# A change to a kernel

A Trainium2 kernel in raw Bass. Each change is traced through the code before it is run; then its result is given, and at the end why.

## The inputs

From the reference program:

~~~python
D_MODEL = 1024
BATCH = 1
SEQ = 256
DEPTH = 1
MIX_WIDTH = D_MODEL
CONV_CH = MIX_WIDTH // 2
RWKV_CH = MIX_WIDTH - CONV_CH
RWKV_HEAD = 64
RWKV_HEADS = RWKV_CH // RWKV_HEAD
CONV_WIDTH = 31
LORA_W = 64
LORA_A = 64
LORA_G = 128
RWKV_PROJ = 3 * RWKV_CH + LORA_W + LORA_A + LORA_G
IN_PROJ = 2 * CONV_CH + RWKV_PROJ
RWKV_SPLITS = [RWKV_CH, 2 * RWKV_CH, 3 * RWKV_CH, 3 * RWKV_CH + LORA_W, 3 * RWKV_CH + LORA_W + LORA_A]
PEER_HEADS = 8
PEER_NKEYS = 128
PEER_EXPERTS = PEER_NKEYS * PEER_NKEYS
PEER_DQ = 256
PEER_TOPK = 16
PEER_CHUNK = 128
RMS_EPS = 1e-6
LN_EPS = 1e-5
GN_EPS = 64e-5
F32 = jnp.float32
HEAD_DIM = 128
DSA_HEADS = 4
MOBA_HEADS = 4
IDX_HEADS = 8
IDX_DIM = 64
DSA_TOPK_MAX = 256
MOBA_BLOCK = 256
MOBA_TOPK = 3
D_FF = -(-8 * D_MODEL // 768) * 256
ROPE_THETA = 10000.0
EPS = 1e-6
NEG = -1e30
DSA_Q_BLOCK = 128
MOBA_Q_BLOCK = 32
DSA_W = DSA_HEADS * HEAD_DIM
MOBA_W = MOBA_HEADS * HEAD_DIM
IN_W = sum(IN_SIZES)
N_MOD = 6
def setup_inputs(seed=0):
    out = dict(first_inputs(seed))
    for name, value in second_inputs(seed + 1).items():
        if name != "x":
            out[name + "_2"] = value
    return out
def setup_inputs(seed=0):
    import zlib
    import numpy as np
    out = dict(_drawn_inputs(seed))
    spreads = {}
    factors = {'norm_mix_g': 4.509,
     'conv_dw_b': 5.268,
     'conv_ln_w': 6.759,
     'conv_ln_b': 6.914,
     'rwkv_w2': 2.905,
     'rwkv_a0': 4.147,
     'rwkv_k_k': 3.416,
     'rwkv_k_a': 3.591,
     'rwkv_gn_w': 7.424,
     'rwkv_gn_b': 7.369,
     'norm_ffn_g': 8.0,
     'g_mix_norm_2': 5.077,
     'g_ffn_norm_2': 4.07,
     'g_q_dsa_2': 8.0,
     'g_k_dsa_2': 8.0,
     'g_q_moba_2': 8.0,
     'g_k_moba_2': 8.0}
    for name, (base, spread) in spreads.items():
        noise = np.random.default_rng([zlib.crc32(name.encode()), seed]).standard_normal(out[name].shape)
        drawn = base * np.exp(spread * noise) if base else spread * noise
        out[name] = __import__('jax').numpy.asarray(drawn.astype(out[name].dtype))
    for name, factor in factors.items():
        out[name] = (out[name] * factor).astype(out[name].dtype)
    return out
~~~

## The kernel

This version passes the check below. Parts that the changes do not touch are left out, as marked.

~~~python
from contextlib import ExitStack
import numpy as np
import concourse.bass as bass
from concourse import mybir
ALU = mybir.AluOpType
ACT = mybir.ActivationFunctionType
F32 = mybir.dt.float32
U32 = mybir.dt.uint32
F32R = mybir.dt.float32r
AX_X = mybir.AxisListType.X
P = 128
D = 1024
KT = D // P
T = 256
TT = T // P
CH = 512
CT = CH // P
TAPS = 31
NPROJ = 14
C = 64
NC = T // C
HEADS, NKEYS, TOPK = 8, 128, 16
NSEL = HEADS * TOPK
# ... lines 24 to 30 left out
RING = 4
SLOT = KT * 512
GRING = 8
# ... lines 34 to 39 left out
for _name, _w in VECS:
# ... lines 41 to 46 left out
for _name, _w in CONSTS:
    CCOL[_name] = (_n, _w)
    _n += _w
# ... lines 50 to 61 stand in the diff
        o, w = CCOL[name]
        c[:, o:o + w] = a
    r = np.arange(P)[:, None] % C
# ... lines 65 to 95 left out
def build(nc, xT_in, vecs_in, consts_in, slots_in, experts_in, out):
    with ExitStack() as ctx:
        def sb(name, shape, dt=F32):
            return ctx.enter_context(nc.sbuf_tensor(name, shape, dt))
        def sem(name):
            return ctx.enter_context(nc.semaphore(name))
        psum = [ctx.enter_context(nc.psum_tensor(f"bank{i}", [P, 512], F32)) for i in range(8)]
# ... lines 103 to 105 left out
        uT = sb("uT", [P, KT, T])
        mixT = sb("mixT", [P, KT, T])
        vec = sb("vec", [P, NVEC])
        con = sb("con", [P, NCONST])
        mod1 = sb("mod1", [P, 48])
        mod2 = sb("mod2", [P, 48])
        gain = sb("gain", [P, 4, KT])
        csil = sb("csil", [P, 2, KT, 32])
        rstd = sb("rstd", [P, T])
        epsc = sb("epsc", [P, 4])
        ARENA = 28300
        arena_at = -(-nc.sbuf_base // 32) * 32
        arena = sb("arena", [P, ARENA])
# ... lines 119 to 130 left out
        def cst(name):
            o, w = CCOL[name]
            return con[:, o:o + w]
        def vcol(name, j=0, n=1):
            return vec[:, VCOL[name] + j:VCOL[name] + j + n]
        ident, ones, bones = cst("ident"), cst("ones"), cst("bones")
        slot_loaded = [sem(f"slot_loaded{i}") for i in range(RING)]
        slot_used = [sem(f"slot_used{i}") for i in range(RING)]
        def slot(n, width=512, kts=KT, rounded=False):
            return (ring_r if rounded else ring)[:, n % RING, 0:kts * width].rearrange("p (k n) -> p k n", k=kts)
        def wait_slot(eng, n):
            eng.wait_ge(slot_loaded[n % RING], 16 * (n // RING + 1))
        def free_slot(ins, n):
            ins.then_inc(slot_used[n % RING], 1)
        def load_slots(eng, first, last):
            for n in range(first, min(last, NSLOTS)):
                if n >= RING:
                    eng.wait_ge(slot_used[n % RING], n // RING)
                eng.dma_start(ring[:, n % RING, :], slots_in[n]).then_inc(slot_loaded[n % RING], 16)
        def after(name, part=None):
            o, w = SLOTS[name]
            return o + (w if part is None else part) + RING
# ... lines 153 to 161 left out
        seq_v, seq_a, seq_g = sem("seq_v"), sem("seq_a"), sem("seq_g")
        chains = {}
        def chain(key, eng, s):
            if key not in chains:
                chains[key] = Chain(eng, s)
            chains[key].eng = eng
            return chains[key]
# ... lines 169 to 189 stand in the diff
        def act_mod_row(act, q):
            act.wait_ge(gv_row, q + 1)
# ... lines 192 to 198 stand in the diff
                if q > first:
                    pe_mod_cols(pe, q - 1)
            pe_mod_cols(pe, last - 1)
        c_ready, c_zero, in_ready = sem("c_ready"), sem("c_zero"), sem("in_ready")
        with nc.Block() as block:
            @block.sync
            def _(sp):
                sp.dma_start(vec[:], vecs_in).then_inc(in_ready, 16)
                load_slots(sp, 0, 2)
                sp.dma_start(con[:], consts_in).then_inc(in_ready, 16)
                sp.dma_start(xT[:], xT_in).then_inc(in_ready, 16)
# ... lines 210 to 219 left out
            def _(pe):
                pe.wait_ge(c_ready, 2)
                pe_mod(pe, 0, 4)
# ... lines 223 to 230 left out
                v(dve.tensor_tensor(mod1[:, 0:16], psum[7][:, 0:16], vcol("ada_b", 0, 16), ALU.add))
# ... lines 232 to 282 left out
            def _(act):
                act_squares(act, lambda k: None)
            @block.tensor
            def _(pe):
                pe_sum_squares(pe)
# ... lines 288 to 328 left out
            def dve_lo(self, dve, i):
                if i < len(self.pieces):
                    dve.wait_ge(split_hi, self.base + i + 1)
                    dve.tensor_tensor(self.weights(i, True), self.weights(i), self.hi[:, i % self.buffers],
                                      ALU.subtract).then_inc(split_lo, 1)
# ... lines 334 to 354 left out
        LEAD = 3
# ... lines 356 to 361 left out
        win = Split([(SLOTS["w_in"][0] + s, 512, col, i) for i, (s, col) in enumerate(w_in_tiles[:SPLIT])],
                    KT, uT, 10496, in_mm)
        with nc.Block() as block:
            @block.sync
            def _(sp):
                load_slots(sp, after("ada"), after("ada2"))
            @block.gpsimd
            def _(pool):
                pool.memset(pB[:, :, 0:1], 0.0).then_inc(in_zero, 1)
                pool.memset(ypad[:, :, 0:TAPS - 1], 0.0).then_inc(in_zero, 1)
# ... lines 372 to 457 left out
        B0 = 8960
# ... lines 459 to 474 left out
        with nc.Block() as block:
            @block.sync
            def _(sp):
                load_slots(sp, after("ada2"), after("ada3"))
# ... lines 479 to 578 left out
            def _(pe):
                n = SLOTS["lora"][0]
                wait_slot(pe, n)
                lora = ring[:, n % RING, :]
                pe.wait_ge(rw["th"], 1)
                pe.wait_ge(rw["sg"], 1)
                def col(ct):
# ... lines 586 to 622 left out
        def bdm(at):
            return area(at, CT, P)
        names = ["Po", "Q", "QT", "N", "RB", "RK", "tb", "tk"]
        mat = {n: bdm(i * 512) for i, n in enumerate(names)}
# ... lines 627 to 635 stand in the diff
        sq = area(512, NC, CT, C)
        rc_mm, rc_ev, rc_zero, rc_half, rc_sum, rc_var, rc_sd = (sem(f"rc_{x}") for x in ("mm", "ev", "zero", "half", "sum", "var", "sd"))
        def two(bank, n=P):
            return psum[bank][:, 0:2 * n].rearrange("p (c x) -> p c x", c=2)
        class Steps:
            (G1, G3, G2, TV, P2, M2, TB, TK, L1R, L1W, L2R, L2W, L3R, L3W, RN, Q_, QT_, Z_, Q2T, Y_, U_, S_,
             Y) = range(23)
            COUNT = 2 * 23
        S = Steps
        NEEDS = {S.P2: S.G3, S.M2: S.G3, S.L1R: S.M2, S.L1W: S.M2, S.L2R: S.L1W, S.L2W: S.L1W, S.L3R: S.L2W,
# ... lines 646 to 648 left out
        with nc.Block() as block:
            @block.gpsimd
            def _(pool):
# ... lines 652 to 656 left out
                for a in (RP[0][:, :, 0, :], WM[0][:, :, 0, :], RP[1][:, :, 1, :], WM[1][:, :, 1, :]):
                    g(pool.memset(a[0:64, :, C:P], 0.0))
# ... lines 659 to 675 stand in the diff
                            for j in range(2):
                                for i, (l, r_) in enumerate(terms):
# ... lines 678 to 714 left out
                    products(S.Y_, [(m("Po"), part(RP[0], 0))])
                    products(S.U_, [(part(RP[1], 0), lambda ct: Rn[:, ct, :])], C)
# ... lines 717 to 730 stand in the diff
                for c in range(NC):
# ... lines 732 to 738 stand in the diff
                        s = H[head]
                        return dve.tensor_tensor(dst[s, tiles(h), head * C:head * C + C], two(bank, width)[s, :, off:off + C],
                                                 cst(mask)[s].unsqueeze(1).to_broadcast([64, 2, C]), ALU.mult)
                    def last(ins):
                        ins.then_inc(rc_ev, 1)
                    def copy(k, dst):
                        for h in HALVES:
                            last(dve.tensor_copy(dst[:, tiles(h)], two(begin(k, h))))
# ... lines 747 to 811 left out
                bc = [P, NC * CT, C]
# ... lines 813 to 827 left out
                for c in range(NC):
                    dve.wait_ge(rc_mm, NC * S.COUNT + c + 1)
# ... lines 830 to 833 left out
                dve.wait_ge(rc_ev, NC * (S.COUNT + 2))
                for ct in range(CT):
                    v(dve.tensor_scalar(yT[:, ct, :], yT[:, ct, :], vcol("rwkv_gn_w", ct), vcol("rwkv_gn_b", ct),
# ... lines 837 to 848 stand in the diff
                           squares=True):
            mm, ev = sem(tag + "_mm"), sem(tag + "_ev")
            s0 = SLOTS[name][0]
            sp3 = Split([(s0 + s, width, col, i) for i, (s, col) in enumerate(tiles)], kts, rhs, at, mm, buffers,
                        x_split)
            with nc.Block() as block:
                @block.sync
                def _(sp):
                    load_slots(sp, *load)
                @block.tensor
                def _(pe):
                    for i in range(len(tiles)):
                        sp3.pe_products(pe, i, psum[i][:, 0:T], wait_x=not x_split).then_inc(mm, 1)
# ... lines 862 to 864 left out
                def _(act):
# ... lines 866 to 870 left out
                    for i in range(len(tiles)):
                        sp3.act_hi(act, i + LEAD)
                        if squares:
                            act.wait_ge(ev, i + 1)
                            act.activation(uT[:, i, :], xT[:, i, :], ACT.Square).then_inc(nm_sq, 1)
                @block.vector
                def _(dve):
# ... lines 878 to 882 left out
                    for i, (s, _) in enumerate(tiles):
                        sp3.dve_lo(dve, i + LEAD)
                        dve.wait_ge(mm, i + 1)
                        dve.scalar_tensor_tensor(xT[:, i, :], psum[i][:, 0:T], gates[:, i:i + 1], xT[:, i, :],
                                                 ALU.mult, ALU.add).then_inc(ev, 1)
# ... lines 888 to 978 stand in the diff
                            if op is not ops[0]:
                                dve.wait_ge(tk_ready, count[0] - n + 1)
                            op(j).then_inc(tk_ready, 1)
                            count[0] += 1
                    dve.wait_ge(tk_ready, count[0])
                def top16(src, wrk, vals, inds, n):
                    lanes([lambda j: dve.max(vals(j)[:, 0:8], src(j)),
                           lambda j: dve.max_index(inds(j)[:, 0:8], vals(j)[:, 0:8], src(j)),
# ... lines 987 to 1131 stand in the diff
                for tt in range(TT):
                    for h in range(2):
                        act.copy(ptok[:, tt, 512 * h:512 * h + 512], psum[2 * tt + h][:, :]).then_inc(px_ev, 1)
                act_squares(act, lambda k: act.wait_ge(px_out, k + 1))
            @block.tensor
            def _(pe):
                pe.wait_ge(px_ev, 2 * TT)
# ... lines 1139 to 1147 left out
            def _(dve):
                for k in range(KT):
                    dve.wait_ge(px_mm, k // 2 + 1)
                    dve.scalar_tensor_tensor(xT[:, k, :], psum[4 + k // 2][:, (k % 2) * T:(k % 2 + 1) * T],
                                             mod1[:, 40 + k:41 + k], xT[:, k, :], ALU.mult, ALU.add).then_inc(px_out, 1)
# ... lines 1153 to 1156 left out
            def _(act):
                act.wait_ge(nm_ms, norms[0] + 1)
                inverse_root(act, rstd[:], psum[0][:, 0:T], 1.0 / D, epsc[:, 0:1], nm_rstd,
                             2 * norms[0] + 1).then_inc(nm_rstd, 1)
                act_squares(act, lambda k: act.wait_ge(nm_n, KT * norms[0] + k + 1))
            @block.vector
            def _(dve):
                dve.wait_ge(nm_rstd, 2 * norms[0] + 2)
                for k in range(KT):
                    dve.scalar_tensor_tensor(xT[:, k, :], xT[:, k, :], vcol("final_g", k), rstd[:],
                                             ALU.mult, ALU.mult).then_inc(nm_n, 1)
            @block.tensor
            def _(pe):
                norms[0] += 1
                pe_sum_squares(pe)
# ... lines 1172 to 1179 left out
        def item(kind, s, col, dst, func=ACT.Copy, scale=1.0):
# ... lines 1181 to 1191 left out
        i2_mm, i2_ev = sem("i2_mm"), sem("i2_ev")
        i2_feat = [n for n, it in enumerate(items) if it[0] == "feat"]
        wi2 = Split([(SLOTS["w_in2"][0] + items[n][1], 512, items[n][2], n) for n in i2_feat], KT, uT, 11552, i2_mm)
# ... lines 1195 to 1201 stand in the diff
                for n, (kind, s, col, *_) in enumerate(items):
                    if n == 0 or items[n - 1][1] != s:
                        wait_slot(pe, s0 + s)
# ... lines 1205 to 1207 left out
                    if kind == "feat":
                        wi2.pe_products(pe, i2_feat.index(n), bank[:, 0:T]).then_inc(i2_mm, 1)
# ... lines 1210 to 1221 left out
            def _(act):
                s0 = SLOTS["w_in2"][0]
# ... lines 1224 to 1233 left out
            def _(dve):
                mix2_norm.dve(dve, wi2)
                for i in range(LEAD, len(i2_feat)):
                    wi2.dve_lo(dve, i)
# ... lines 1238 to 1261 left out
                    act.sem_inc(slot_used[(SLOTS["gates"][0] + n // 4) % RING], 1)
# ... lines 1263 to 1397 left out
        at = {x: sem("at_" + x) for x in ("s", "sm", "max", "exp", "rec", "p", "t", "pT", "o", "oT")}
# ... lines 1399 to 1403 left out
            def _(sp):
                load_slots(sp, after("w_in2"), after("gates"))
# ... lines 1406 to 1486 left out
            def _(sp):
                load_slots(sp, after("gates"), after("w_br"))
            @block.tensor
            def _(pe):
                for n in range(16):
                    if n >= 8:
                        pe.wait_ge(br_ev, n - 7)
                    wbr.pe_products(pe, n, psum[n % 8][:, 0:T], 4 * (n // 8)).then_inc(br_mm, 1)
            @block.scalar
            def _(act):
                wbr.act_start(act)
                for n in range(LEAD, 16):
                    wbr.act_hi(act, n)
# ... lines 1500 to 1528 left out
            def _(sp):
                load_slots(sp, after("w_out2"), after("w_gu"))
# ... lines 1531 to 1578 left out
        out_done = sem("out_done")
        with nc.Block() as block:
            @block.sync
            def _(sp):
                sp.dma_start(out, xT[:]).then_inc(out_done, 16)
                sp.wait_ge(out_done, 16)
STOP = None
def kernel(**inputs):
    import concourse.bacc as bacc
    from concourse.bass_utils import run_bass_kernel_spmd
    w = {k: np.asarray(v) for k, v in inputs.items()}
# ... lines 1590 to 1596 stand in the diff
    def fill(name, a, width=512):
        s0, n = SLOTS[name]
# ... lines 1599 to 1605 left out
    tiles(SLOTS["w_in"][0] + 5, np.concatenate([wi, np.zeros((D, 256), np.float32)], axis=1))
    s = SLOTS["lora"][0]
    slots[s, 0:64, 0:CH] = w["rwkv_w2"][0]
    slots[s, 64:128, 0:CH] = w["rwkv_a2"][0]
    slots[s, :, CH:2 * CH] = w["rwkv_g2"][0]
# ... lines 1611 to 1617 stand in the diff
        tiles(s + j, wi[:, j * 512:(j + 1) * 512])
    tiles(s + 4, np.concatenate([wi[:, 2048:2120], np.zeros((D, 440), np.float32)], axis=1))
# ... lines 1620 to 1632 left out
    experts = np.concatenate([w["peer_u"][0], w["peer_v"][0]], axis=1)
# ... lines 1634 to 1643 left out
~~~

## The check

Each version is built for the chip and then run in the instruction-level simulator with its race detector on. The run must end, and the outputs must be finite and agree with the reference within bounds. A version can fail by a data race, a semaphore race, a deadlock, NaN or inf, wrong values, a read of memory that it has not written, or a refusal by the build. The simulator fills memory that was never written with NaN and refuses most reads of bytes that still belong to an earlier tile. The race detector takes semaphore waits and drains, with what follows from them, as order. Queue order serves between TensorE's matmuls and transposes, except in the row-tile case below; on another engine it does not order a compute instruction's write after an earlier compute instruction's read, whatever the distance. It also counts as data races, when nothing orders them, two engines on one PSUM bank and 32-partition quadrant, reads included; two matmuls from different row tiles of one tiling mode into one bank and quadrant; and two Pool instructions in which different Q7 cores both read or both write the same 16 partitions, the cores being counted from each operand's start partition. A wait on an engine's compute instruction covers its earlier compute instructions. Most reads of SBUF or PSUM bytes last written under another tensor's name are refused, padding included.

## Change 1, to the kernel above

~~~diff
--- before.py
+++ after.py
@@ -50,12 +50,13 @@
 NCONST = _n
 SLOTS = {}
 _n = 0
-for _name, _w in [("ada", 4), ("w_in", 6), ("ada2", 2), ("lora", 1), ("ada3", 6), ("w_out", 2), ("w_q", 4),
-                  ("keys", 1), ("mod2", 12),
+for _name, _w in [("ada", 4), ("w_in", 6), ("ada2", 2), ("lora", 1), ("ada3", 6), ("mod2", 12), ("w_out", 2),
+                  ("w_q", 4),
                   ("w_in2", 10), ("rope", 1), ("gates", 2), ("w_br", 2), ("w_out2", 2), ("w_gu", 11), ("w_down", 8)]:
     SLOTS[_name] = (_n, _w)
     _n += _w
 NSLOTS = _n
+KEYS_AT = NSLOTS
 def shape_constants():
     c = np.zeros((P, NCONST), np.float32)
     def put(name, a):
@@ -169,21 +170,26 @@
         GV = [(0, SLOTS[n][0] + i) for n in ("ada", "ada2", "ada3") for i in range(SLOTS[n][1])]
         GV += [(1, SLOTS["mod2"][0] + i) for i in range(12)]
         gv_row, gv_out, gv_col = sem("gv_row"), sem("gv_out"), sem("gv_col")
+        mod1_read = sem("mod1_read")
         mrow = area(ARENA - 512, 512)
+        def row_bank(q):
+            return 6 if 12 <= q < 18 else 5 + q % 2
         def pe_mod_row(pe, q):
             which, n = GV[q]
             wait_slot(pe, n)
-            if q >= 2:
+            if 13 <= q < 18:
+                pe.wait_ge(gv_out, q)
+            elif q >= 2:
                 pe.wait_ge(gv_out, q - 1)
             for k in range(KT):
                 g = 32 * (k % 4)
-                ins = pe.matmul(psum[5 + q % 2][g:g + 32, :], csil[:, which, k, :], slot(n)[:, k, :],
+                ins = pe.matmul(psum[row_bank(q)][g:g + 32, :], csil[:, which, k, :], slot(n)[:, k, :],
                                 start=(k < 4), stop=(k >= 4))
             ins.then_inc(gv_row, 1)
         def pe_mod_cols(pe, q):
             pe.wait_ge(gv_out, q + 1)
             for m in range(4):
-                col = 4 * (q % 12) + m
+                col = 4 * q + m
                 ins = pe.matmul(psum[7][:, col:col + 1], mrow[:, m * P:(m + 1) * P], ones[:, 0:1],
                                 start=True, stop=True)
             ins.then_inc(gv_col, 1)
@@ -192,7 +198,7 @@
             act.sem_inc(slot_used[GV[q][1] % RING], 1)
             if q:
                 act.wait_ge(gv_col, q)
-            act.copy(mrow, psum[5 + q % 2][:, :]).then_inc(gv_out, 1)
+            act.copy(mrow, psum[row_bank(q)][:, :]).then_inc(gv_out, 1)
         def pe_mod(pe, first, last):
             for q in range(first, last):
                 pe_mod_row(pe, q)
@@ -627,9 +633,9 @@
         RP, WM = ([area(4608 + (2 * j + i) * 1024, CT, 2, P) for j in range(2)] for i in range(2))
         Ss = area(4096, CT, C)
         Vs = area(4352, CT, C)
-        Us = area(B0 + 18448, CT, C)
-        Rn = area(B0 + 18704, CT, C)
-        st = area(B0 + 18960, 3, NC, CT)
+        Us = area(8704, CT, C)
+        Rn = area(B0 + 18448, CT, C)
+        st = area(B0 + 18704, 3, NC, CT)
         yT = T0
         Ybd = uT[:, :, :].rearrange("p a (d x) -> p (a d) x", d=2).rearrange("p (c e) x -> p c e x", c=NC)
         yn = area(B0 + 17424, NC, CT, C)
@@ -659,17 +665,26 @@
                     g(pool.memset(a[64:128, :, 0:C], 0.0))
                 g(pool.memset(Ybd, 0.0))
                 pool.memset(Ss, 0.0).then_inc(rc_zero, 1)
+            @block.sync
+            def _(sp):
+                load_slots(sp, after("ada3"), after("mod2"))
             @block.tensor
             def _(pe):
+                pe_mod_row(pe, 12)
+                pe.wait_ge(mod1_read, 1)
+                pe_mod_row(pe, 13)
+                pe_mod_cols(pe, 12)
+                pe_mod_row(pe, 14)
+                pe_mod_cols(pe, 13)
                 pe.wait_ge(rc_zero, 1)
                 for c in range(NC):
                     base = c * S.COUNT
                     def begin(k, h):
                         n = base + 2 * k + h
-                        need = max(n - 6, base + 2 * NEEDS[k] + h + 1 if k in NEEDS else 0, 0)
+                        need = max(n - 5, base + 2 * NEEDS[k] + h + 1 if k in NEEDS else 0, 0)
                         if need > 0:
                             pe.wait_ge(rc_ev, need)
-                        return n % 7
+                        return n % 6
                     def products(k, terms, n=P):
                         for h in HALVES:
                             b = begin(k, h)
@@ -717,14 +732,32 @@
                     products(S.S_, [(m("tb"), lambda ct: Us[:, ct, :]), (m("tk"), lambda ct: Vs[:, ct, :])], C)
                     products(S.Y, [(bd(BDr), lambda ct: Ss[:, ct, :]), (m("RB"), lambda ct: Us[:, ct, :]),
                                    (m("RK"), lambda ct: Vs[:, ct, :])], C)
+                    pe_mod_cols(pe, 14 + c)
+                    if c < NC - 1:
+                        pe_mod_row(pe, 15 + c)
+                pe.wait_ge(rc_ev, NC * S.COUNT)
+                pe_mod_row(pe, 18)
+                pe_mod_row(pe, 19)
+                pe_mod_cols(pe, 18)
+                pe_mod_row(pe, 20)
                 for c in range(NC):
                     pe.wait_ge(rc_ev, NC * S.COUNT + c + 1)
                     for ct in range(CT):
                         ins = pe.transpose(psum[c][:, ct * P:(ct + 1) * P], Ybd[:, c, ct, :], ident)
                     ins.then_inc(rc_mm, 1)
+                for q in (21, 22, 23):
+                    pe_mod_cols(pe, q - 2)
+                    pe_mod_row(pe, q)
+                pe_mod_cols(pe, 22)
+                pe_mod_cols(pe, 23)
             @block.vector
             def _(dve):
                 v = chain("v", dve, seq_v)
+                dve.wait_ge(gv_col, 12)
+                dve.tensor_tensor(mod1[:, 16:48], psum[7][:, 16:48], vcol("ada_b", 16, 32),
+                                  ALU.add).then_inc(mod1_read, 1)
+                dve.wait_ge(mod1_read, 1)
+                v(dve.scalar_tensor_tensor(gain[:, 1, :], mod1[:, 32:40], 1.0, vcol("norm_ffn_g", 0, 8), ALU.add, ALU.mult))
                 dve.wait_ge(rc_zero, 1)
                 halves = [0]
                 H = (slice(0, 64), slice(64, 128))
@@ -732,7 +765,7 @@
                     base = c * S.COUNT
                     def begin(k, h):
                         dve.wait_ge(rc_mm, base + 2 * k + h + 1)
-                        return (base + 2 * k + h) % 7
+                        return (base + 2 * k + h) % 6
                     def tiles(h):
                         return slice(2 * h, 2 * h + 2)
                     def masked(dst, bank, h, head, mask, width=P, off=0):
@@ -837,12 +870,19 @@
                                         ALU.mult, ALU.add))
                 v(dve.tensor_tensor(yT, yT, bv, ALU.add))
                 v(dve.tensor_tensor(mixT[:, 4:8, :], yT, gate, ALU.mult))
-                v(dve.tensor_tensor(mod1[:, 16:48], psum[7][:, 16:48], vcol("ada_b", 16, 32), ALU.add))
-                v(dve.scalar_tensor_tensor(gain[:, 1, :], mod1[:, 32:40], 1.0, vcol("norm_ffn_g", 0, 8), ALU.add, ALU.mult))
+                dve.wait_ge(gv_col, 24)
+                v(dve.tensor_tensor(mod2[:, 0:48], psum[7][:, 48:96], vcol("b_mod_2", 0, 48),
+                                  ALU.add))
+                v(dve.scalar_tensor_tensor(gain[:, 2, :], mod2[:, 8:16], 1.0, vcol("g_mix_norm_2", 0, 8), ALU.add, ALU.mult))
+                v(dve.scalar_tensor_tensor(gain[:, 3, :], mod2[:, 32:40], 1.0, vcol("g_ffn_norm_2", 0, 8), ALU.add, ALU.mult))
             @block.scalar
             def _(act):
+                for q in range(12, 19):
+                    act_mod_row(act, q)
                 act.wait_ge(rc_var, 1)
                 act.activation(st[:, 2], st[:, 1], ACT.Sqrt).then_inc(rc_sd, 1)
+                for q in range(19, 24):
+                    act_mod_row(act, q)
         if STOP == "rwkv":
             return
         def residual_block(tag, name, tiles, rhs, gates, load, at, width=512, kts=KT, buffers=6, x_split=None,
@@ -888,91 +928,148 @@
                         if i == len(tiles) - 1 or tiles[i + 1][0] != s:
                             dve.sem_inc(slot_used[(s0 + s) % RING], 1)
         eight = [(i // 4, (i % 4) * P) for i in range(8)]
-        residual_block("o1", "w_out", eight, mixT, mod1[:, 16:24], (after("ada3"), after("w_out")), 0)
+        residual_block("o1", "w_out", eight, mixT, mod1[:, 16:24], (after("mod2"), after("w_out")), 0)
         if STOP == "w_out":
             return
         ffn_norm = Norm(gain[:, 1, :], mod1[:, 24:32])
         NHP = 2 * HEADS
-        qT = area(0, NHP, T)
-        utok = area(4096, TT, D)
-        wq_mm, wq_ev, ut_mm = sem("wq_mm"), sem("wq_ev"), sem("ut_mm")
-        wq = Split([(SLOTS["w_q"][0] + i // 4, 512, (i % 4) * P, i) for i in range(NHP)], KT, uT, 6144, wq_mm)
+        NROW = TT * NSEL
+        DIAGS = 4
+        utok = area(0, TT, D)
+        prob = area(10240, TT, NSEL)
+        expert = area(10496, TT, NSEL).bitcast(U32)
+        hdot = area(10752, NROW)
+        hgel = area(11008, NROW)
+        diag = area(11264, DIAGS, P)
+        ROWS_AT = ARENA - GRING * 2 * D
+        rows = area(ROWS_AT, GRING, 2 * D)
+        assert ROWS_AT >= 11264 + DIAGS * P
+        ptok = area(0, TT, D)
+        keys = mixT[:, :, :].rearrange("p a (b k) -> p (a b) k", k=NKEYS)
+        temps = uT[:, :, :].rearrange("p a t -> p (a t)")
+        def temp(at, *shape):
+            n = int(np.prod(shape))
+            names = "abcd"[:len(shape)]
+            return temps[:, at:at + n].rearrange(f"p ({' '.join(names)}) -> p {' '.join(names)}",
+                                                 **{k: x for k, x in zip(names[1:], shape[1:])})
+        top, topi, topu = temp(0, TT, 2, TOPK), temp(64, TT, 2, TOPK), temp(128, TT, 2, TOPK).bitcast(U32)
+        work = temp(192, 2 * TT, NKEYS)
+        cand, cwork = temp(704, TT, TOPK * TOPK), temp(1216, TT, TOPK * TOPK)
+        hot = temp(1216, TT, TOPK, TOPK)
+        best, posu = temp(1728, TT, TOPK), temp(1760, TT, TOPK).bitcast(U32)
+        half_u, half_f = temp(1792, TT, TOPK).bitcast(U32), temp(1824, TT, TOPK)
+        pick = temp(1856, 2, TT, TOPK)
+        den = temp(1920, TT, 1)
+        wq_mm, wq_ev, ut_mm, ut_ev = sem("wq_mm"), sem("wq_ev"), sem("ut_mm"), sem("ut_ev")
+        keys_loaded = sem("keys_loaded")
+        sc_mm, sc_used, tk_ready, tk_best, tk_exp, tk_expert = (
+            sem(x) for x in ("sc_mm", "sc_used", "tk_ready", "tk_best", "tk_exp", "tk_expert"))
+        row_loaded = [sem(f"row_loaded{j}") for j in range(GRING)]
+        rows_used, dotted, gelued, diag_ready = (sem(x) for x in ("rows_used", "dotted", "gelued", "diag_ready"))
+        px_ev, px_mm, px_out = sem("px_ev"), sem("px_mm"), sem("px_out")
+        wq = Split([(SLOTS["w_q"][0] + i // 4, 512, (i % 4) * P, i) for i in range(NHP)], KT, uT, 2048, wq_mm,
+                   buffers=4)
+        def q_tile(i):
+            return slot(SLOTS["w_q"][0] + i // 4)[:, 0:TT, (i % 4) * P:(i % 4 + 1) * P]
+        def row_of(h, tt, k):
+            return (h * TT + tt) * TOPK + k
+        def picked(a, h):
+            return a[:, :, h * TOPK:(h + 1) * TOPK]
         with nc.Block() as block:
             @block.sync
             def _(sp):
-                load_slots(sp, after("w_out"), after("w_q"))
+                sp.dma_start(mixT[:, :, :].rearrange("p a t -> p (a t)"), slots_in[KEYS_AT][:, 0:NHP * NKEYS]
+                             ).then_inc(keys_loaded, 16)
+                load_slots(sp, after("w_out"), SLOTS["w_in2"][0])
+                sp.wait_ge(rows_used, NROW - GRING)
+                load_slots(sp, SLOTS["w_in2"][0], after("w_q"))
+            @block.gpsimd
+            def _(pool):
+                for h in range(HEADS):
+                    pool.wait_ge(tk_expert, h + 1)
+                    for tt in range(TT):
+                        for k in range(TOPK):
+                            r = row_of(h, tt, k)
+                            if r >= GRING:
+                                pool.wait_ge(rows_used, r - GRING + 1)
+                            at = h * TOPK + k
+                            pool.indirect_dma_start(rows[:, r % GRING, :], None, experts_in,
+                                                    bass.IndirectOffsetOnAxis(ap=expert[:, tt, at:at + 1], axis=0)
+                                                    ).then_inc(row_loaded[r % GRING], 16)
             @block.tensor
             def _(pe):
-                wq.pe_products(pe, 0, psum[0][:, 0:T]).then_inc(wq_mm, 1)
+                def piece(i):
+                    if i >= 2:
+                        pe.wait_ge(wq_ev, i - 1)
+                    wq.pe_products(pe, i, psum[4 + i % 2][:, 0:T]).then_inc(wq_mm, 1)
+                def scores(h):
+                    pe.wait_ge(wq_ev, 2 * h + 2)
+                    if h == 0:
+                        pe.wait_ge(keys_loaded, 16)
+                    if h >= 2:
+                        pe.wait_ge(sc_used, h - 1)
+                    for tt in range(TT):
+                        for p in range(2):
+                            ins = pe.matmul(psum[6 + h % 2][:, (2 * tt + p) * NKEYS:(2 * tt + p + 1) * NKEYS],
+                                            q_tile(2 * h + p)[:, tt, :], keys[:, 2 * h + p, :],
+                                            start=True, stop=True)
+                    ins.then_inc(sc_mm, 1)
+                piece(0)
+                piece(1)
                 for tt in range(TT):
                     for h in range(2):
                         for j in range(4):
-                            ins = pe.transpose(psum[4 + 2 * tt + h][:, j * P:(j + 1) * P],
+                            ins = pe.transpose(psum[2 * tt + h][:, j * P:(j + 1) * P],
                                                uT[:, 4 * h + j, tt * P:(tt + 1) * P], ident)
                         ins.then_inc(ut_mm, 1)
-                for i in range(1, NHP):
-                    if i >= 4:
-                        pe.wait_ge(wq_ev, i - 3)
-                    wq.pe_products(pe, i, psum[i % 4][:, 0:T]).then_inc(wq_mm, 1)
-            @block.vector
-            def _(dve):
-                ffn_norm.dve(dve, wq)
-                for i in range(LEAD, NHP):
-                    wq.dve_lo(dve, i)
+                scores(0)
+                piece(2)
+                piece(3)
+                scores(1)
+                for i in range(4, NHP):
+                    piece(i)
+                pe.wait_ge(ut_ev, 2 * TT)
+                for h in range(HEADS):
+                    for tt in range(TT):
+                        for k in range(TOPK):
+                            r = row_of(h, tt, k)
+                            if (tt, k) == (0, 8) and h < HEADS - 2:
+                                scores(h + 2)
+                            pe.wait_ge(diag_ready, r + 1)
+                            for half in range(2):
+                                ins = pe.matmul(psum[2 * tt + half][:, :], diag[:, r % DIAGS, :],
+                                                rows[:, r % GRING, D + 512 * half:D + 512 * half + 512],
+                                                start=(h == 0 and k == 0), stop=(h == HEADS - 1 and k == TOPK - 1))
+                            ins.then_inc(rows_used, 1)
             @block.scalar
             def _(act):
+                def best_exp(h):
+                    act.wait_ge(tk_best, h + 1)
+                    act.activation(picked(prob, h), picked(prob, h), ACT.Exp).then_inc(tk_exp, 1)
                 ffn_norm.act(act, wq)
-                for tt in range(TT):
-                    for h in range(2):
-                        act.wait_ge(ut_mm, 2 * tt + h + 1)
-                        act.copy(utok[:, tt, 512 * h:512 * h + 512], psum[4 + 2 * tt + h][:, :])
-                s0 = SLOTS["w_q"][0]
                 for i in range(NHP):
                     wq.act_hi(act, i + LEAD)
                     act.wait_ge(wq_mm, i + 1)
-                    if i % 4 == 3:
-                        act.sem_inc(slot_used[(s0 + i // 4) % RING], 1)
-                    act.copy(qT[:, i, :], psum[i % 4][:, 0:T]).then_inc(wq_ev, 1)
-        top = area(6144, TT, NHP, TOPK)
-        topi = area(6656, TT, NHP, TOPK)
-        topu = area(7168, TT, NHP, TOPK).bitcast(U32)
-        work = area(7680, 8, P)
-        keys = area(17000, NHP, NKEYS)
-        cand = area(8704, HEADS, TOPK * TOPK)
-        cwork = area(10752, HEADS, TOPK * TOPK)
-        best = area(12800, TT, HEADS, TOPK)
-        posu = area(13056, TT, HEADS, TOPK).bitcast(U32)
-        half_u = area(13312, HEADS, TOPK).bitcast(U32)
-        half_f = area(13440, HEADS, TOPK)
-        pick = area(13568, 2, HEADS, TOPK)
-        hot = area(13824, HEADS, TOPK, TOPK)
-        prob = area(15872, TT, HEADS, TOPK)
-        expert = area(16128, TT, NSEL).bitcast(U32)
-        den = area(16384, TT, HEADS)
-        best0 = area(16400, TT, HEADS, TOPK)
-        keys_out, sc_mm, sc_used, tk_ready, tk_best, tk_exp = (sem(x) for x in ("keys_out", "sc_mm", "sc_used", "tk_ready", "tk_best", "tk_exp"))
-        with nc.Block() as block:
-            @block.sync
-            def _(sp):
-                load_slots(sp, after("w_q"), after("mod2"))
-            @block.tensor
-            def _(pe):
-                pe.wait_ge(keys_out, 1)
-                for g in range(2 * CT):
-                    if g >= 5:
-                        pe.wait_ge(sc_used, g - 4)
-                    tt = g // 4
-                    for j in range(4):
-                        hp = 4 * (g % 4) + j
-                        ins = pe.matmul(psum[g % 5][:, j * P:(j + 1) * P], qT[:, hp, tt * P:(tt + 1) * P],
-                                        keys[:, hp, :], start=True, stop=True)
-                    ins.then_inc(sc_mm, 1)
-                    if g in (4, 7):
-                        pe_mod(pe, *((12, 14) if g == 4 else (14, 24)))
+                    act.copy(q_tile(i), psum[4 + i % 2][:, 0:T].rearrange("p (a b) -> p a b", a=TT)).then_inc(wq_ev, 1)
+                    if i == 1:
+                        for n in range(2 * TT):
+                            act.wait_ge(ut_mm, n + 1)
+                            act.copy(utok[:, n // 2, 512 * (n % 2):512 * (n % 2) + 512], psum[n][:, :]).then_inc(ut_ev, 1)
+                    if i == 9:
+                        best_exp(0)
+                for h in range(HEADS):
+                    for tt in range(TT):
+                        for k in range(TOPK):
+                            r = row_of(h, tt, k)
+                            act.wait_ge(dotted, r + 1)
+                            act.activation(hgel[:, r:r + 1], hdot[:, r:r + 1], ACT.Gelu).then_inc(gelued, 1)
+                            if tt == 1 and k == 3 and h < HEADS - 1:
+                                best_exp(h + 1)
             @block.vector
             def _(dve):
                 v = chain("v", dve, seq_v)
                 count = [0]
+                bc = [P, TT, TOPK, TOPK]
                 def lanes(ops, n):
                     for op in ops:
                         for j in range(n):
@@ -987,145 +1084,85 @@
                            lambda j: dve.match_replace(wrk(j), vals(j)[:, 0:8], src(j), TAKEN),
                            lambda j: dve.max(vals(j)[:, 8:16], wrk(j)),
                            lambda j: dve.max_index(inds(j)[:, 8:16], vals(j)[:, 8:16], wrk(j))], n)
-                for tt in range(TT):
-                    for g in range(4):
-                        dve.wait_ge(sc_mm, 4 * tt + g + 1)
-                        top16(lambda j: psum[(4 * tt + g) % 5][:, j * P:(j + 1) * P], lambda j: work[:, j, :],
-                              lambda j: top[:, tt, 4 * g + j, :], lambda j: topu[:, tt, 4 * g + j, :], 4)
-                        dve.sem_inc(sc_used, 1)
-                    v(dve.tensor_copy(topi[:, tt], topu[:, tt]))
-                    bc = [P, HEADS, TOPK, TOPK]
-                    v(dve.tensor_tensor(cand.rearrange("p h (a b) -> p h a b", a=TOPK),
-                                        top[:, tt, 0::2, :].unsqueeze(3).to_broadcast(bc),
-                                        top[:, tt, 1::2, :].unsqueeze(2).to_broadcast(bc), ALU.add))
-                    top16(lambda j: cand[:, j, :], lambda j: cwork[:, j, :], lambda j: best[:, tt, j, :],
-                          lambda j: posu[:, tt, j, :], HEADS)
-                    dve.tensor_tensor(best0[:, tt], best[:, tt], best[:, tt, :, 0:1].to_broadcast([P, HEADS, TOPK]),
+                def key_top(h):
+                    dve.wait_ge(sc_mm, h + 1)
+                    if h % 2:
+                        dve.sem_inc(slot_used[(SLOTS["w_q"][0] + h // 2) % RING], 1)
+                    top16(lambda j: psum[6 + h % 2][:, j * NKEYS:(j + 1) * NKEYS], lambda j: work[:, j, :],
+                          lambda j: top[:, j // 2, j % 2, :], lambda j: topu[:, j // 2, j % 2, :], 2 * TT)
+                    dve.sem_inc(sc_used, 1)
+                    v(dve.tensor_copy(topi, topu))
+                    v(dve.tensor_tensor(cand.rearrange("p t (a b) -> p t a b", a=TOPK),
+                                        top[:, :, 0, :].unsqueeze(3).to_broadcast(bc),
+                                        top[:, :, 1, :].unsqueeze(2).to_broadcast(bc), ALU.add))
+                def cand_top(h):
+                    top16(lambda j: cand[:, j, :], lambda j: cwork[:, j, :], lambda j: best[:, j, :],
+                          lambda j: posu[:, j, :], TT)
+                    dve.tensor_tensor(picked(prob, h), best, best[:, :, 0:1].to_broadcast([P, TT, TOPK]),
                                       ALU.subtract).then_inc(tk_best, 1)
-                    for half, (op, by) in enumerate(((ALU.logical_shift_right, 4), (ALU.bitwise_and, 15))):
-                        v(dve.tensor_scalar(half_u, posu[:, tt], by, None, op))
-                        v(dve.tensor_copy(half_f, half_u))
-                        v(dve.tensor_tensor(hot, half_f.unsqueeze(3).to_broadcast(bc),
-                                            cst("iota").unsqueeze(1).unsqueeze(1).to_broadcast(bc), ALU.is_equal))
-                        v(dve.tensor_tensor(hot, hot, topi[:, tt, half::2, :].unsqueeze(2).to_broadcast(bc), ALU.mult))
-                        v(dve.tensor_reduce(pick[:, half], hot, AX_X, ALU.add))
+                def decode(h, half):
+                    op, by = ((ALU.logical_shift_right, 4), (ALU.bitwise_and, 15))[half]
+                    v(dve.tensor_scalar(half_u, posu, by, None, op))
+                    v(dve.tensor_copy(half_f, half_u))
+                    v(dve.tensor_tensor(hot, half_f.unsqueeze(3).to_broadcast(bc),
+                                        cst("iota").unsqueeze(1).unsqueeze(1).to_broadcast(bc), ALU.is_equal))
+                    v(dve.tensor_tensor(hot, hot, topi[:, :, half, :].unsqueeze(2).to_broadcast(bc), ALU.mult))
+                    v(dve.tensor_reduce(pick[:, half], hot, AX_X, ALU.add))
+                def experts(h):
                     v(dve.scalar_tensor_tensor(pick[:, 0], pick[:, 0], float(NKEYS), pick[:, 1], ALU.mult, ALU.add))
-                    v(dve.tensor_copy(expert[:, tt].rearrange("p (h k) -> p h k", h=HEADS), pick[:, 0]))
-                    dve.wait_ge(tk_exp, tt + 1)
-                    v(dve.tensor_reduce(den[:, tt], prob[:, tt], AX_X, ALU.add))
-                    v(dve.reciprocal(den[:, tt], den[:, tt]))
-                    v(dve.tensor_tensor(prob[:, tt], prob[:, tt], den[:, tt].unsqueeze(2).to_broadcast([P, HEADS, TOPK]),
-                                        ALU.mult))
-                dve.wait_ge(gv_col, 24)
-                v(dve.tensor_tensor(mod2[:, 0:48], psum[7][:, 0:48], vcol("b_mod_2", 0, 48), ALU.add))
-                v(dve.scalar_tensor_tensor(gain[:, 2, :], mod2[:, 8:16], 1.0, vcol("g_mix_norm_2", 0, 8), ALU.add, ALU.mult))
-                v(dve.scalar_tensor_tensor(gain[:, 3, :], mod2[:, 32:40], 1.0, vcol("g_ffn_norm_2", 0, 8), ALU.add, ALU.mult))
-            @block.scalar
-            def _(act):
-                n = SLOTS["keys"][0]
-                wait_slot(act, n)
-                act.copy(keys, slot(n, NKEYS, NHP)).then_inc(keys_out, 1)
-                act.wait_ge(keys_out, 1)
-                act.sem_inc(slot_used[n % RING], 1)
-                for q in range(12, 24):
-                    if q == 16:
-                        act.wait_ge(tk_best, 1)
-                        act.activation(prob[:, 0], best0[:, 0], ACT.Exp).then_inc(tk_exp, 1)
-                    act_mod_row(act, q)
-                act.wait_ge(tk_best, 2)
-                act.activation(prob[:, 1], best0[:, 1], ACT.Exp).then_inc(tk_exp, 1)
-        if STOP == "topk":
-            return
-        HALF = GRING
-        BODY = 2 * HALF
-        DIAGS = 4
-        rows = area(10752, GRING, 2 * D)
-        ROWS_AT = 10752
-        prob2 = area(0, TT, NSEL)
-        expert2 = area(256, TT, NSEL).bitcast(U32)
-        stage = area(512, 2, HALF).bitcast(U32)
-        pstage = area(528, BODY)
-        hdot = area(544, BODY)
-        hgel = area(560, BODY)
-        zrow = area(576, 512)
-        diag = area(1088, DIAGS, P)
-        dump = area(1600, D)
-        ptok = area(6144, TT, D)
-        assert ROWS_AT + GRING * 2 * D <= ARENA and ROWS_AT >= 6144 + TT * D
-        pe_copied = sem("pe_copied")
-        row_loaded = [sem(f"row_loaded{j}") for j in range(GRING)]
-        staged, pstaged, rows_used, dotted, gelued, diag_ready, z_ready, turn = (
-            sem(x) for x in ("staged", "pstaged", "rows_used", "dotted", "gelued", "diag_ready", "z_ready", "turn"))
-        px_ev, px_mm, px_out = sem("px_ev"), sem("px_mm"), sem("px_out")
-        with nc.Block() as block:
-            @block.vector
-            def _(dve):
-                dve.tensor_copy(prob2, prob.rearrange("p t h k -> p t (h k)"))
-                dve.tensor_copy(expert2, expert)
-        LOOPS = NSEL // BODY
-        with nc.Block() as block:
-            @block.gpsimd
-            def _(pool):
-                for tt in range(TT):
-                    with pool.Fori(0, LOOPS) as i:
-                        for half in range(2):
-                            k = 2 * (tt * LOOPS) + half
-                            pool.wait_ge(rows_used, i * BODY + (tt * NSEL + half * HALF + 1))
-                            pool.tensor_copy(stage[:, half, :], expert2[:, tt, bass.ds(i * BODY + half * HALF, HALF)]
-                                             ).then_inc(staged, 1)
-                            pool.wait_ge(staged, i * 2 + (k + 1))
-                            pool.sem_inc(turn, 1)
-                            for j in range(HALF):
-                                pool.wait_ge(rows_used, i * BODY + (tt * NSEL + half * HALF + j + 1))
-                                pool.sem_inc(turn, 1)
-                                pool.indirect_dma_start(rows[:, j, :], None, experts_in,
-                                                        bass.IndirectOffsetOnAxis(ap=stage[:, half, j:j + 1], axis=0)
-                                                        ).then_inc(row_loaded[j], 16)
-            @block.vector
-            def _(dve):
-                v = chain("v", dve, seq_v)
-                dve.memset(zrow, 0.0).then_inc(z_ready, 1)
-                dve.sem_inc(diag_ready, 1)
-                def make_diag(tt, i, q):
-                    dve.wait_ge(gelued, i * BODY + (tt * NSEL + q + 1))
-                    dve.wait_ge(rows_used, i * BODY + (tt * NSEL + q + GRING - DIAGS + 1))
-                    dve.tensor_scalar(diag[:, q % DIAGS, :], ident, hgel[:, q:q + 1], pstage[:, q:q + 1],
+                    dve.tensor_copy(picked(expert, h), pick[:, 0]).then_inc(tk_expert, 1)
+                def gates(h):
+                    dve.wait_ge(tk_exp, h + 1)
+                    v(dve.tensor_reduce(den[:, :, 0], picked(prob, h), AX_X, ALU.add))
+                    v(dve.reciprocal(den[:, :, 0], den[:, :, 0]))
+                    v(dve.tensor_tensor(picked(prob, h), picked(prob, h), den.to_broadcast([P, TT, TOPK]), ALU.mult))
+                def make_diag(h, tt, k):
+                    r, at = row_of(h, tt, k), h * TOPK + k
+                    dve.wait_ge(gelued, r + 1)
+                    if r >= DIAGS:
+                        dve.wait_ge(rows_used, r - DIAGS + 1)
+                    dve.tensor_scalar(diag[:, r % DIAGS, :], ident, hgel[:, r:r + 1], prob[:, tt, at:at + 1],
                                       ALU.mult, ALU.mult).then_inc(diag_ready, 1)
-                for tt in range(TT):
-                    with dve.Fori(0, LOOPS) as i:
-                        dve.wait_ge(diag_ready, i * BODY + (tt * NSEL + 1))
-                        dve.tensor_copy(pstage, prob2[:, tt, bass.ds(i * BODY, BODY)]).then_inc(pstaged, 1)
-                        dve.wait_ge(pstaged, i + (tt * LOOPS + 1))
-                        for q in range(BODY):
-                            dve.wait_ge(row_loaded[q % GRING], i * 32 + (tt * LOOPS * 32 + 16 * (q // GRING + 1)))
-                            dve.tensor_tensor_reduce(dump, rows[:, q % GRING, 0:D], utok[:, tt, :], 1.0, 0.0,
-                                                     ALU.mult, ALU.add, hdot[:, q:q + 1]).then_inc(dotted, 1)
-                            if q:
-                                make_diag(tt, i, q - 1)
-                            dve.wait_ge(dotted, i * BODY + (tt * NSEL + q + 1))
-                        make_diag(tt, i, BODY - 1)
-            @block.scalar
-            def _(act):
-                for tt in range(TT):
-                    with act.Fori(0, LOOPS) as i:
-                        for q in range(BODY):
-                            act.wait_ge(dotted, i * BODY + (tt * NSEL + q + 1))
-                            act.activation(hgel[:, q:q + 1], hdot[:, q:q + 1], ACT.Gelu).then_inc(gelued, 1)
-            @block.tensor
-            def _(pe):
-                pe.wait_ge(z_ready, 1)
-                for b in range(2 * TT):
-                    pe.matmul(psum[b][:, :], ident, zrow, start=True, stop=False, skip_group_check=True)
-                pe.sem_inc(rows_used, GRING)
-                for tt in range(TT):
-                    with pe.Fori(0, LOOPS) as i:
-                        for q in range(BODY):
-                            pe.wait_ge(diag_ready, i * BODY + (tt * NSEL + q + 2))
-                            for h in range(2):
-                                ins = pe.matmul(psum[2 * tt + h][:, :], diag[:, q % DIAGS, :],
-                                                rows[:, q % GRING, D + 512 * h:D + 512 * h + 512],
-                                                start=False, stop=False, skip_group_check=True)
-                            ins.then_inc(rows_used, 1)
+                ffn_norm.dve(dve, wq)
+                wq.dve_lo(dve, 3)
+                wq.dve_lo(dve, 4)
+                dve.wait_ge(ut_mm, 2 * TT)
+                key_top(0)
+                wq.dve_lo(dve, 5)
+                cand_top(0)
+                wq.dve_lo(dve, 6)
+                decode(0, 0)
+                wq.dve_lo(dve, 7)
+                decode(0, 1)
+                experts(0)
+                for i in range(8, NHP):
+                    wq.dve_lo(dve, i)
+                gates(0)
+                before = None
+                for h in range(HEADS):
+                    for tt in range(TT):
+                        for k in range(TOPK):
+                            r = row_of(h, tt, k)
+                            dve.wait_ge(row_loaded[r % GRING], 16 * (r // GRING + 1))
+                            dve.tensor_tensor_reduce(rows[:, r % GRING, 0:D], rows[:, r % GRING, 0:D], utok[:, tt, :],
+                                                     1.0, 0.0, ALU.mult, ALU.add, hdot[:, r:r + 1]).then_inc(dotted, 1)
+                            if before:
+                                make_diag(*before)
+                            before = (h, tt, k)
+                            if h == HEADS - 1:
+                                continue
+                            if (tt, k) == (0, 2):
+                                key_top(h + 1)
+                            if (tt, k) == (0, 6):
+                                cand_top(h + 1)
+                            if (tt, k) == (0, 9):
+                                decode(h + 1, 0)
+                            if (tt, k) == (0, 12):
+                                decode(h + 1, 1)
+                                experts(h + 1)
+                            if (tt, k) == (1, 10):
+                                gates(h + 1)
+                make_diag(*before)
         with nc.Block() as block:
             @block.scalar
             def _(act):
@@ -1195,7 +1232,7 @@
         with nc.Block() as block:
             @block.sync
             def _(sp):
-                load_slots(sp, after("mod2"), after("w_in2"))
+                load_slots(sp, after("w_q"), after("w_in2"))
             @block.tensor
             def _(pe):
                 s0 = SLOTS["w_in2"][0]
@@ -1590,7 +1627,7 @@
     def cols(a):
         return np.asarray(a).reshape(-1, P).T
     vecs = np.ascontiguousarray(np.concatenate([cols(w[name]) for name, _ in VECS], axis=1))
-    slots = np.zeros((NSLOTS, P, SLOT), np.float32)
+    slots = np.zeros((NSLOTS + 1, P, SLOT), np.float32)
     def tiles(n, a):
         k = a.shape[0] // P
         slots[n, :, 0:k * a.shape[1]] = a.reshape(k, P, -1).transpose(1, 0, 2).reshape(P, -1)
@@ -1611,7 +1648,7 @@
     fill("mod2", w["w_mod_2"][0])
     fill("w_out", w["w_out"][0])
     fill("w_q", w["peer_w_q"][0])
-    slots[SLOTS["keys"][0], :, 0:2048] = w["peer_sub_keys"][0].reshape(16, NKEYS, P).transpose(2, 0, 1).reshape(P, -1)
+    slots[KEYS_AT, :, 0:2048] = w["peer_sub_keys"][0].reshape(16, NKEYS, P).transpose(2, 0, 1).reshape(P, -1)
     wi = w["w_in_2"][0]
     s = SLOTS["w_in2"][0]
     for j in range(4):
~~~

### Trace

1. Hunks in order.
 - SLOTS: mod2 moves before w_out, "keys" goes, and KEYS_AT = NSLOTS.
 - Modulation rows: `row_bank`, `mod1_read`, and bank 7 columns `4 * q`.
 - Us, Rn and st move in the arena.
 - Recurrence: 6 banks instead of 7, with mod2 rows interleaved on PE, ACT and SP.
 - The end of the DVE stream writes mod2 and gain.
 - o1 gets new load bounds.
 - w_q, topk and gather merge into one block. Temporaries sit in uT, keys in mixT, q in ring slots. Banks are 0-3 rows, 4-5 q, 6-7 scores.
 - w_in2 load bounds change. Host slots gain one entry.

2. Slot numbers: ada 0-3, w_in 4-9, ada2 10-11, lora 12, ada3 13-18, mod2 19-30, w_out 31-32, w_q 33-36, w_in2 37-46. Load ranges are 23..34 (recurrence), 35..36 (o1), 37..36 (empty) then 37..40 (merged), and 41..50 (w_in2). They are contiguous. Load 23 waits slot_used[3] >= 5, the release of slot 19 by `act_mod_row` q=12. Load 34 needs slot 30, released at q=23. Both releases fall inside the same block, so this closes.

3. Do the mod rows race in bank 6? Row 12 waits gv_out 11 while row 11 also used bank 6. The old code read bank 7 in this block with no wait on gv_col, so rows up to 11 end in an earlier block, and `dve.wait_ge(gv_col, 12)` agrees. Row 13 waits gv_out 13, the copy of row 12. Row 17 waits 17, the copy of 16. Row 18 uses bank 5 after `rc_ev >= 184`. Row 19 (bank 6) waits 18, the copy of 17. Row 20 (bank 5) waits 19, the copy of 18. Rows 21 to 23 follow the same parity. No overlap.

4. Could these rows deadlock? ACT q waits gv_col q, from cols(q-1). PE order is row 12, row 13, cols 12, row 14, cols 13. Row 13 needs the copy of 12, which needs gv_col 12, already present. Row 14 needs the copy of 13, which needs cols 12, issued earlier. In the loop, c=0 gives cols 14 and row 15, and c=3 gives cols 17. ACT handles 18, then waits rc_var. PE issues rows 19 and 20 and the Ybd transposes, none of which needs ACT's row 19; only cols 19 does, after them. The DVE statistics need PE only through the recurrence. The order holds.

5. Bank 7: columns 16-47 are read by DVE, then mod1_read. PE passes `wait_ge(mod1_read, 1)` before cols 12 writes columns 48-51. Columns 48-95 are read after gv_col 24. start=True clears bits and not data, as the Trainium skill's PSUM page says, so earlier columns survive.

6. Six banks: `need` n-5 means evictions 0..n-6 are done, and bank n%6 was last used by n-6. DVE uses the same modulus in the printed `begin`. Lines 747 to 811 are left out, so any second read of an evicted bank is not visible.

7. Arena in that block: RP and WM end at 4608+4096 = 8704, Us is 8704-8960 = B0, yn ends at 27408, Rn ends at 27664, st ends at 27712, and mrow starts at 27788. The old st at 27920 would have met mrow, and the new place avoids it. Whether another live tile sits at 8704 is in left-out lines.

8. Merged block space: utok is 0-2048. The wq Split starts at 2048 with four 1024-column buffers (4096); if split copies of uT also take 4096, it ends at 10240, where prob begins. Split's body is left out. prob, expert, hdot, hgel and diag end at 11776; rows start at 28300-16384 = 11916. mrow overlaps rows, but its last reader is two blocks back. The uT temporaries run 192, 704, 1216, 1728, ..., 1922, below 2048. hot shares cwork, and `lanes` ends with a full tk_ready wait.

9. Is uT overwritten while it is read? key_top(0) follows `dve.wait_ge(ut_mm, 2 * TT)`, after PE's transposes. Those need uT intact, so the split does not change it in place, and with split copies in the arena later pieces do not read uT. Closed as far as printed.

10. q in the ring: ACT writes q_tile(i) after wq_mm i+1, in the columns of piece i, kts 0 and 1. Other pieces use other columns. Slot 33 is freed in key_top(1) after sc_mm 2, and scores(1) is the last reader of tiles 2 and 3. Slot 36 is freed in key_top(7). Keys arrive in mixT with a wait on 16, and o1, the last mixT reader, is behind a block end.

11. Progress at the start: hi(3) and hi(4) are issued at ACT i=0 and 1, with buffers=4 needing mm 0 and 1. At i=1 ACT waits ut_mm 4; PE's transposes precede scores(0), which needs wq_ev 2, already given. DVE runs lo 3, lo 4, then key_top(0), with scores(0) before piece 2. At i=9 ACT waits tk_best 1. Piece 9 needed lo(9), issued by DVE after cand_top(0), so it is met. gates(0) sits after lo(15) and tk_exp comes at i=9. No cycle.

12. Main loop: scores(h+2) waits sc_used h+1, given by key_top(h), on the bank of that parity. key_top(h+1) at (0,2) needs scores(h+1), issued a head earlier. At r=0 the gather needs tk_expert 1 only. At r=8 pool waits rows_used 1. DVE at r waits row_loaded 16*(r//8+1), issues the dot, then diag r-1 waits gelued r and rows_used r-4. At r=255 the last diag is made after the loop. tk_best h+2 comes at (0,6), ACT waits for it at (1,3), and gates waits tk_exp at (1,10). All forward.

13. Reuse of data: the dot's in-place write covers rows columns 0-1023 and PE reads 1024-2047. The next gather waits for PE, which followed diag_ready, gelued and dotted. best is reread by the unwaited subtract, but the later v waits cover it before cand_top(h+1) writes. The v wait must come after the instruction, since `cand_top(0)` reads cand in `dve.max` with no covering wait of its own. Banks 0-3 are restarted by PE after ut_ev 4.

14. Values: the lane j columns match (2tt+p)*128, and pick is high*128+low. start is set once per bank at h=0, k=0, and scores stay in banks 6 and 7, so the has_written bits of the row groups are not cleared. The slots_in extent is set by left-out lines, with the host array one larger.

15. Weighing: no printed line fails. The riskiest new access is the uT scratch beside the wq pieces, closed by the ut_mm wait; next is bank 6 reuse, closed by gv_out q. The remaining doubt is the left-out arena neighbours and bank reads in the recurrence. The forecast is that the run ends with matching values.

Verdict before the run: it passes the check (chance of passing: 77 in 100).

### Result

The version passed the check. It also gave the right result on a Trainium2 chip.

## Why change 1 passed

A near version failed with a data race:

~~~text
RaceCondition: Single-core race (core 0)
WRITE(arena) without proper synchronization with prior op WRITE(arena) which is Activation instruction #101, but this WRITE is only synchronized with Activation instructions through #100.
Prior Instruction I-2970 : ACT TensorCopy wait:S[gv_col]>=14 out=[dt.float32@arena_set+27788:[[28300, 128], [1, 512]]] in=[dt.float32@bank6_set:[[512, 128], [1, 512]]]  update:S[gv_out]++1
[cut]
~~~

From that version to this one (the hunks that bear on the fault; 11 others are left out):

~~~diff
--- before.py
+++ after.py
@@ -634,7 +634,7 @@
         Ss = area(4096, CT, C)
         Vs = area(4352, CT, C)
-        Us = area(B0 + 18448, CT, C)
-        Rn = area(B0 + 18704, CT, C)
-        st = area(B0 + 18960, 3, NC, CT)
+        Us = area(8704, CT, C)
+        Rn = area(B0 + 18448, CT, C)
+        st = area(B0 + 18704, 3, NC, CT)
         yT = T0
         Ybd = uT[:, :, :].rearrange("p a (d x) -> p (a d) x", d=2).rearrange("p (c e) x -> p c e x", c=NC)
~~~

The version holds because the recurrence's buffers no longer share bytes with `mrow = area(ARENA - 512, 512)`, columns 27788 to 28299. `act_mod_row` now writes `mrow` while the recurrence runs.

With `Rn = area(B0 + 18448, CT, C)` and `st = area(B0 + 18704, 3, NC, CT)`, Rn covers 27408 to 27663 and st 27664 to 27711. Us moves to 8704 to 8959, between WM's end at 8704 and B0 at 8960.

The near version kept Rn at 27664 to 27919 and st at 27920 to 27967. Both cut into `mrow`. Its message names the ACT copy to arena+27788 that waits `S[gv_col]>=14`, which is `act_mod_row` for q = 14. A later arena write is ordered only through Activation instruction #100, not #101. That write is not named. It is likely the recurrence's write of Rn, with st a further overlap.

The deciding rule comes from the message and the statement of the check: two engines' writes to the same bytes need a semaphore wait between them. The addresses come from the code. No printed wait orders q = 14's copy before the recurrence's writes of Rn in its first chunk (PE first waits for that copy in `pe_mod_cols(pe, 14 + c)`, at the chunk's end), so disjoint columns are the protection.

The trace in hindsight. Step 7 decided it: Rn ends at 27664 and st at 27712, below 27788. It named only the old st as meeting `mrow`; the old Rn, 27664 to 27920, also met it. Step 15 left this risk out of its ranking.

Step 4 is false in "only cols 19 does": row 21 waits `gv_out` 20, which also needs row 19's copy; the order still holds. Steps 1 and 14 say the host array gains an entry. It is `NSLOTS + 1` long, but `NSLOTS` fell by one when "keys" left the list, so its length is unchanged.

Steps 6, 8, 9 and 11 rested partly on left-out lines: second bank reads, the size and place of Split's copies, and the waits of `act_hi`. Step 13 guessed how `v` waits. The pass settles these doubts, and step 7's about a neighbour at 8704, for the simulator; the chip run gave the right values.

To carry over. When work that writes a scratch area at the end of an arena moves into another block, add up the start and end of every buffer live in that block against the scratch, including buffers that only partly reach into it.
